# A change to a kernel

A Trainium2 kernel in raw Bass. Each change is traced through the code before it is run; then its result is given, and at the end why.

## The inputs

From the reference program:

~~~python
D_MODEL = 1024
BATCH = 1
SEQ = 256
DEPTH = 2
HEAD_DIM = 64
N_HEADS_MOBA = 4
N_HEADS_FOX = 4
N_HEADS_MLA = 4
N_HEADS_DIL = 4
W_MOBA = N_HEADS_MOBA * HEAD_DIM
W_FOX = N_HEADS_FOX * HEAD_DIM
W_DIL = N_HEADS_DIL * HEAD_DIM
MOBA_BLOCK = 256
MOBA_TOPK = 3
MOBA_Q_CHUNK = 64
Q_BLOCK = 128
MLA_Q_RANK = 192
MLA_KV_RANK = 128
MLA_NOPE_DIM = 64
MLA_ROPE_DIM = 32
MLA_V_DIM = 64
MLA_Q_UP = N_HEADS_MLA * (MLA_NOPE_DIM + MLA_ROPE_DIM)
MLA_KV_UP = N_HEADS_MLA * (MLA_NOPE_DIM + MLA_V_DIM)
W_MLA = N_HEADS_MLA * MLA_V_DIM
DILATED_CONFIGS = ((128, 1), (512, 4), (2048, 16))
ROPE_THETA = 10000.0
RMS_EPS = 1e-6
D_FF = -(-8 * D_MODEL // (3 * 256)) * 256
IN_SIZES = (3 * W_MOBA, 3 * W_FOX, N_HEADS_FOX, MLA_Q_RANK, MLA_KV_RANK, MLA_ROPE_DIM, 3 * W_DIL)
D_IN = 3 * W_MOBA + 3 * W_FOX + N_HEADS_FOX + MLA_Q_RANK + MLA_KV_RANK + MLA_ROPE_DIM + 3 * W_DIL
MIX_WIDTH = W_MOBA + W_FOX + W_MLA + W_DIL
CHUNK = 64
D_FF_2 = 2816
CONV_W = D_MODEL
CONV_K = 3
def setup_inputs(seed=0):
    out = dict(first_inputs(seed))
    for name, value in second_inputs(seed + 1).items():
        if name != "x":
            out[name + "_2"] = value
    return out
def setup_inputs(seed=0):
    import zlib
    import numpy as np
    out = dict(_drawn_inputs(seed))
    spreads = {}
    factors = {'g_mla_q': 8.0,
     'g_mla_kv': 5.022,
     'ffn1_post_2': 3.288,
     'b_gate_2': 26.604,
     'b_pool_group_2': 8.0,
     'pool_scale_2': 2.949,
     'ffn2_pre_2': 2.682,
     'ffn2_post_2': 3.986}
    for name, (base, spread) in spreads.items():
        noise = np.random.default_rng([zlib.crc32(name.encode()), seed]).standard_normal(out[name].shape)
        drawn = base * np.exp(spread * noise) if base else spread * noise
        out[name] = __import__('jax').numpy.asarray(drawn.astype(out[name].dtype))
    for name, factor in factors.items():
        out[name] = (out[name] * factor).astype(out[name].dtype)
    return out
~~~

## The kernel

This version passes the check below. Parts that the changes do not touch are left out, as marked.

~~~python
from contextlib import ExitStack
import numpy as np
import concourse.bass as bass
from concourse import mybir
F32 = mybir.dt.float32
F32R = mybir.dt.float32r
BF16 = mybir.dt.bfloat16
I32 = mybir.dt.int32
ALU = mybir.AluOpType
ACT = mybir.ActivationFunctionType
AX_X = mybir.AxisListType.X
P = 128
S = 256
DM = 1024
NK = DM // P
DFF = 2816
FC = 256
NJ = DFF // FC
LAYERS = 2
H = 4
HD = 64
ROPE_D = 32
QR, KVR = 192, 128
QRH = QR // 2
EPS = 1e-6
NEG = 1.0e30
ROPE_THETA = 10000.0
WINDOWS = (2, 4, 8, 16)
C_MOBA, C_FOX = 0, 3 * H * HD
C_FG = 2 * 3 * H * HD
C_CQ = C_FG + H
C_CKV = C_CQ + QR
C_KR = C_CKV + KVR
C_DIL = C_KR + ROPE_D
D_IN = C_DIL + 3 * H * HD
NC1 = D_IN // 512
REM = D_IN - 512 * NC1
IN2 = 6 * DM
NC2 = IN2 // 512
SLOTS = 3
UNIT = 2048
SM_KV, SM_Q = NK * REM, NK * REM + 512
SLOTW = SM_Q + 2 * 384
U_IN, U_SMALL, U_OUT, U_FFN, U1 = 0, 10, 11, 15, 48
V_FFN1, V_IN, V_PG, V_PO, V_CO, V_WO, V_FFN2, U2 = 0, 33, 57, 60, 64, 68, 72, 105
BASE2 = LAYERS * U1
assert U1 % SLOTS == 0 and U2 % SLOTS == 0
PIECES = [(0, 0), (0, 1), (1, 0), (1, 1)]
def at(l, n, k):
    return l * n + k
class Unit:
    def __init__(self, base, per, l, k, i=0, step=0):
        self.slot = (base + k) % SLOTS
        self.done = l * per + i * step + (base + k + 1)
        self.turns = l * (per // SLOTS) + i * (step // SLOTS) + ((base + k) // SLOTS + 1)
def first_units(l):
    return lambda k, i=0, step=0: Unit(0, U1, l, k, i, step)
def second_units(l):
    return lambda k, i=0, step=0: Unit(BASE2, U2, l, k, i, step)
def build(nc, A, out):
    with ExitStack() as ctx:
        def sb(name, shape, dt=F32):
            return ctx.enter_context(nc.sbuf_tensor(name, shape, dt))
        def sem(name):
            return ctx.enter_context(nc.semaphore(name))
        Dp = ctx.enter_context(nc.psum_tensor("Dp", [P, 2048], F32))
        Gp = ctx.enter_context(nc.psum_tensor("Gp", [P, 1024], F32))
        Tp = ctx.enter_context(nc.psum_tensor("Tp", [P, 1024], F32))
        def D(t, c, n=512):
            return Dp[:, (2 * t + c) * 512:(2 * t + c) * 512 + n]
        def G(t, n=512):
            return Gp[:, t * 512:t * 512 + n]
        def T(b, n=512, p=P):
            return Tp[0:p, b * 512:b * 512 + n]
        def chunk_bank(c, t, n=512):
            return G(t, n) if c % 3 == 2 else D(c % 3, t, n)
# ... lines 77 to 86 left out
        stage = sb("stage", [P, 2, 512])
# ... lines 88 to 90 left out
        gp = [sb(f"gp{i}", [P, DM]) for i in range(3)]
# ... lines 92 to 107 left out
        Z = sb("Z", [P, 14592])
# ... lines 109 to 111 left out
        ssy, sy, rsy = st[:, 8:12], st[:, 12:14], st[:, 14:16]
# ... lines 113 to 137 left out
        def quarter(c, off):
            return z2[:, c, off:off + DM].rearrange("p (k s) -> p k s", k=4)
# ... lines 140 to 142 left out
        unit_used = sem("unit_used")
        x_loaded = sem("x_loaded")
        x_ready = sem("x_ready")
# ... lines 146 to 155 left out
        class Use:
            def __init__(self, base, per, idx):
                self.base, self.per, self.idx = base, per, idx
            def round(self, l):
                return l * self.per + (self.base + self.idx)
        class Turn(Use):
            def __init__(self, sems, *use):
                Use.__init__(self, *use)
                self.turned, self.gained, self.hi, self.lo, self.squared, self.mean, self.rstd = sems
        class Ffn(Use):
            def __init__(self, sems, *use):
                Use.__init__(self, *use)
                self.gu, self.silu, self.f, self.turned, self.hi, self.lo, self.y = sems
        class Post(Use):
            def __init__(self, sems, *use):
                Use.__init__(self, *use)
                self.squared, self.sum, self.mean, self.rstd, self.scaled = sems
# ... lines 173 to 177 left out
            def __init__(self, n):
                self.t0, self.free0, self.free1 = sem(n + "_t0"), sem(n + "_free0"), sem(n + "_free1")
        p_in1, y_out1 = Proj("pin1"), sem("y_out1")
# ... lines 181 to 184 left out
        f_1 = Ffn(ffn_sems, 0, 1, 0)
        f_21, f_22 = (Ffn(ffn_sems, LAYERS, 2, i) for i in range(2))
        n_mix1, n_ffn1 = (Post(post_sems, 0, 2, i) for i in range(2))
        n_f21, n_mix2, n_f22 = (Post(post_sems, 2 * LAYERS, 3, i) for i in range(3))
        gains_in = [sem("gains_in1"), sem("gains_in2")]
        cur_ready = [sem("cur_ready1"), sem("cur_ready2")]
        fox_staged = sem("fox_staged")
        fg_dve, fg_act, fg_sum, fg_put = sem("fg_dve"), sem("fg_act"), sem("fg_sum"), sem("fg_put")
        ml_sq, ml_pool, ml_norm = sem("ml_sq"), sem("ml_pool"), sem("ml_norm")
        ml_turned, ml_hi, ml_lo = sem("ml_turned"), sem("ml_hi"), sem("ml_lo")
        ml_q, ml_out0, ml_out1, ml_rope = sem("ml_q"), sem("ml_out0"), sem("ml_out1"), sem("ml_rope")
        moba_rope, dil_rope = sem("moba_rope"), sem("dil_rope")
        qk_turned, q_out, k_out = sem("qk_turned"), sem("q_out"), sem("k_out")
        s_done, masked, maxed, neg_max = sem("s_done"), sem("masked"), sem("maxed"), sem("neg_max")
        p_ready, dil_p, recd = sem("p_ready"), sem("dil_p"), sem("recd")
        p_turned, pT_act, pT_dve = sem("p_turned"), sem("pT_act"), sem("pT_dve")
        o_done, o_norm = sem("o_done"), sem("o_norm")
        u_done, biased, sig_done = sem("u_done"), sem("biased"), sem("sig_done")
        pooled, d_hi, d_lo = sem("pooled"), sem("d_hi"), sem("d_lo")
        pg_0, yp_f, yp_hi, yp_lo = sem("pg_0"), sem("yp_f"), sem("yp_hi"), sem("yp_lo")
        ub_turned, ub_out = sem("ub_turned"), sem("ub_out")
        conv, cv_hi, cv_lo = sem("conv"), sem("cv_hi"), sem("cv_lo")
        y_po, y_co, y_wo = sem("y_po"), sem("y_co"), sem("y_wo")
        po_gated, co_gated, mixed = sem("po_gated"), sem("co_gated"), sem("mixed")
        def x1(l, k):
            return l * 8 + 4 * (k + 1)
        def x2(l, k):
            return l * 12 + (LAYERS * 8 + 4 * (k + 1))
        def kinds():
            def heads(c0):
                return [lambda t, h, c=c0 + 256 * j: z[:, t, c + HD * h:c + HD * (h + 1)] for j in range(2)]
            def vals(c0):
                return lambda t, h: z[:, t, c0 + 512 + HD * h:c0 + 512 + HD * (h + 1)]
            mq, mk = heads(C_MOBA)
            dq, dk = heads(C_DIL)
            fd = HD + 2
            md = HD + ROPE_D
            return [
                ("fox", fd, HD ** -0.5, lambda t, h: zq[:, t, h, 0:fd], lambda t, h: zk[:, t, h, 0:fd],
                 vals(C_FOX), causal, C_FOX),
                ("moba", HD, HD ** -0.5, mq, mk, vals(C_MOBA), causal, C_MOBA),
                ("dil", HD, HD ** -0.5, dq, dk, vals(C_DIL), dilm, C_DIL),
                ("mla", md, md ** -0.5, lambda t, h: zq[:, t, h, :], lambda t, h: zk[:, t, h, :],
                 lambda t, h: vm[:, t, h, :], causal, C_FOX + 256),
            ]
        KINDS = kinds()
        MIX_COLS = [C_MOBA, C_MOBA + 128, C_FOX, C_FOX + 128, C_FOX + 256, C_FOX + 384, C_DIL, C_DIL + 128]
        def scores_bank(n, qt):
            if qt == 0:
                v = D(0, n % 2)
            else:
                v = Dp[:, 1024:2048] if n % 2 == 0 else Gp[:, :]
            return v
        def scores_view(n, qt):
            return scores_bank(n, qt).rearrange("p (h s) -> p h s", h=H)
        def heads_out(n, qt):
            return scores_bank(n, qt)[:, 0:H * HD].rearrange("p (h d) -> p h d", h=H)
        block = ctx.enter_context(nc.Block())
        @block.sync
        def _(sp):
            sp.dma_start(x[:, :, :], A["x"].rearrange("a (t p) d -> p (a t) d", p=P)).then_inc(x_loaded, 16)
            def put(unit, parts):
                sp.wait_ge(split_done, unit.done)
                for dst, src in parts:
                    sp.dma_start(dst, src).then_inc(loaded[unit.slot], 16)
            def rows(w):
                return w.rearrange("l (k p) n -> l p k n", p=P)
            def project(units, k, w, l, h, cols, i=0, step=0):
                u = units(k, i, step)
                r = raw[u.slot][:, 0:UNIT].rearrange("p (k n) -> p k n", k=4)
                put(u, [(r[:, 2 * e:2 * e + 2, :], w[l, :, 4 * h + 2 * e:4 * h + 2 * e + 2, cols])
                        for e in range(2)])
            def gate_up(units, k, wg, wu, l, h, gcols, ucols, i=0, step=0):
                u = units(k, i, step)
                r = raw[u.slot][:, 0:UNIT].rearrange("p (k g n) -> p k g n", k=4, g=2)
                put(u, [(r[:, :, 0, :], wg[l, :, 4 * h:4 * h + 4, gcols]),
                        (r[:, :, 1, :], wu[l, :, 4 * h:4 * h + 4, ucols])])
            def down(units, k, w, l, j, i=0, step=0):
                u = units(k, i, step)
                r = raw[u.slot][:, 0:UNIT].rearrange("p (k n) -> p k n", k=2)
                put(u, [(r[:, e:e + 1, :], w[l, :, j, e:e + 1, :]) for e in range(2)])
            def swiglu(units, k0, wg, wu, wd, l, off):
                wdr = wd.rearrange("l (j k p) n -> l p j k n", p=P, k=2)
                for j in range(2):
                    for h in range(2):
                        gate_up(units, k0 + 2 * j + h, wg, wu, l, h, slice(FC * j, FC * j + FC),
                                slice(off + FC * j, off + FC * j + FC))
                down(units, k0 + 4, wdr, l, 0)
                with sp.Fori(0, NJ - 2, 1) as i:
                    for h in range(2):
                        gate_up(units, k0 + 5 + h, wg, wu, l, h, bass.ds(i * FC + 2 * FC, FC),
                                bass.ds(i * FC + (off + 2 * FC), FC), i, 3)
                    down(units, k0 + 7, wdr, l, i + 1, i, 3)
                down(units, k0 + 3 * NJ - 1, wdr, l, NJ - 1)
            w_in, w_out = rows(A["w_in"]), rows(A["w_out"])
            w_g, w_u = rows(A["w_gate"]), rows(A["w_up"])
            with sp.Fori(0, LAYERS, 1) as l:
# ... lines 282 to 285 left out
                u = units(U_SMALL)
                sp.wait_ge(split_done, u.done)
                sm = raw[u.slot]
                sp.dma_start(sm[:, 0:SM_KV].rearrange("p (k n) -> p k n", k=NK),
# ... lines 290 to 321 left out
            for k in range(2):
                u = second_units(LAYERS - 1)(U2 + k)
                sp.wait_ge(split_done, u.done)
                sp.sem_inc(loaded[u.slot], 32)
            sp.wait_ge(x_ready, x2(LAYERS - 1, 3))
            sp.dma_start(out.rearrange("a (t p) d -> p (a t) d", p=P), x[:, :, :]).then_inc(x_out, 16)
            sp.wait_ge(x_out, 16)
        @block.gpsimd
        def _(pool):
# ... lines 331 to 351 left out
            def pow_half(dst, src, n, ready, value, done):
                pool.wait_ge(ready, value)
                pool.tensor_tensor(dst, src, half[:, 0:n], ALU.pow).then_inc(done, 1)
            def input_rstd(l, tn):
                pool.wait_ge(tn.squared, at(tn.round(l), 2, 2))
                pool.sem_inc(waited_pool, 1)
                pool.tensor_scalar(ssx, ssx, 1.0 / DM, EPS, ALU.mult, ALU.add).then_inc(tn.mean, 1)
                pow_half(rsx, ssx, 2, tn.mean, at(tn.round(l), 1, 1), tn.rstd)
            def output_rstd(l, pn, weight):
                pool.wait_ge(pn.squared, at(pn.round(l), 4, 4))
                s4 = ssy.rearrange("p (t c) -> p t c", c=2)
                pool.tensor_tensor(sy, s4[:, :, 0], s4[:, :, 1], ALU.add).then_inc(pn.sum, 1)
                pool.wait_ge(pn.sum, at(pn.round(l), 1, 1))
                pool.sem_inc(waited_pool, 1)
                w = weight ** -2
                pool.tensor_scalar(sy, sy, w / DM, w * EPS, ALU.mult, ALU.add).then_inc(pn.mean, 1)
                pow_half(rsy, sy, 2, pn.mean, at(pn.round(l), 1, 1), pn.rstd)
            with pool.Fori(0, LAYERS, 1) as l:
                input_rstd(l, t_mix1)
                pool.dma_start(gp[0][:, :], A["g_post_mix"][l].partition_broadcast(P)).then_inc(gains_in[0], 16)
                pool.dma_start(gp[1][:, :], A["g_post_ffn"][l].partition_broadcast(P)).then_inc(gains_in[0], 16)
                pool.dma_start(gmla[:, 0:QR], A["g_mla_q"][l].partition_broadcast(P)).then_inc(gains_in[0], 16)
                pool.dma_start(gmla[:, QR:QR + KVR], A["g_mla_kv"][l].partition_broadcast(P)
# ... lines 375 to 390 left out
                pool.sem_inc(waited_pool, 1)
                pool.tensor_scalar(ssm[:, 0:2], ssm[:, 0:2], 1.0 / QR, EPS, ALU.mult, ALU.add).then_inc(ml_pool, 1)
                pool.tensor_scalar(ssm[:, 2:4], ssm[:, 2:4], 1.0 / KVR, EPS, ALU.mult, ALU.add
                                   ).then_inc(ml_pool, 1)
# ... lines 395 to 405 left out
                    def wide(table):
                        return table[:, t, :].unsqueeze(1).broadcast_to([P, 16, 32])
# ... lines 408 to 419 left out
            with pool.Fori(0, LAYERS, 1) as l:
                input_rstd(l, t_f21)
                for j, n in enumerate(("ffn1_post_2", "mix_post_2", "ffn2_post_2")):
                    pool.dma_start(gp[j][:, :], A[n][l].partition_broadcast(P)).then_inc(gains_in[1], 16)
                pool.dma_start(bgate, A["b_gate_2"][l].partition_broadcast(P)).then_inc(gains_in[1], 16)
                output_rstd(l, n_f21, 0.5)
# ... lines 426 to 441 left out
        def _(act):
            act.sem_inc(p_in1.free0, 3)
            act.sem_inc(p_in2.free0, 3)
            def split(u, small=False):
                act.wait_ge(loaded[u.slot], u.turns * 32)
                act.wait_ge(unit_used, u.done)
                if small:
                    nc.scalar.activation(whi[u.slot][0:QRH, SM_Q:SLOTW], raw[u.slot][0:QRH, SM_Q:SLOTW], ACT.Copy)
                n = SM_Q if small else UNIT
                nc.scalar.activation(whi[u.slot][:, 0:n], raw[u.slot][:, 0:n], ACT.Copy).then_inc(hi_done, 1)
            def split_part(u, n):
                act.wait_ge(loaded[u.slot], u.turns * 32)
                act.wait_ge(unit_used, u.done)
                nc.scalar.activation(whi[u.slot][:, 0:n], raw[u.slot][:, 0:n], ACT.Copy).then_inc(hi_done, 1)
            def hi_pieces(l, tn, dst, gained):
                for i, (c, t) in enumerate(PIECES):
                    act.wait_ge(tn.gained if gained else tn.turned, at(tn.round(l), 4, i + 1))
                    src = stage[:, i % 2, :] if gained else T(i % 2)
                    nc.scalar.activation(dst[:, 4 * c:4 * c + 4, P * t:P * t + P],
                                         src.rearrange("p (k s) -> p k s", k=4), ACT.Copy).then_inc(tn.hi, 1)
            def square_x(l, tn, xv):
                act.wait_ge(x_ready, xv)
                for t in range(2):
                    nc.scalar.activation(junk[:, 2 * t:2 * t + 2, :], x[:, t, :].rearrange("p (c n) -> p c n", c=2),
                                         ACT.Square, accum_out=ssx[:, t:t + 1]).then_inc(tn.squared, 1)
            def square_y(l, pn, y_wait):
                for i, (c, t) in enumerate(PIECES):
                    y_wait(act, i)
                    nc.scalar.activation(junk[:, i, :], D(t, c), ACT.Square,
                                         accum_out=ssy[:, 2 * t + c:2 * t + c + 1]).then_inc(pn.squared, 1)
            def swiglu(units, k0, l, f, tn):
                b = [units(k0 + 1)]
                act.wait_ge(tn.rstd, at(tn.round(l), 1, 1))
                def silu(j, ub):
                    for t in range(2):
                        if t == 0:
                            act.wait_ge(f.gu, f.round(l) * NJ + j + 1)
                        else:
                            act.wait_ge(unit_used, ub.done + SLOTS)
                        nc.scalar.activation(gate[:, t, :], G(t, FC), ACT.Silu, scale=rsx[:, t:t + 1]
                                             ).then_inc(f.silu, 1)
                def hi(j):
                    for t in range(2):
                        act.wait_ge(f.turned, f.round(l) * (2 * NJ) + j * 2 + (t + 1))
                        nc.scalar.activation(f_hi[:, :, P * t:P * t + P],
                                             T(t, 256).rearrange("p (k s) -> p k s", k=2), ACT.Copy
                                             ).then_inc(f.hi, 1)
                split(units(k0 + 2))
                silu(0, units(k0 + 1))
                split(units(k0 + 3))
                hi(0)
                split(units(k0 + 4))
                with act.Fori(0, NJ - 2, 1) as i:
                    silu(i + 1, units(k0 + 3, i, 3))
                    split(units(k0 + 5, i, 3))
                    split(units(k0 + 6, i, 3))
                    hi(i + 1)
                    split(units(k0 + 7, i, 3))
                silu(NJ - 1, units(k0 + 3 * NJ - 3))
                split(units(k0 + 3 * NJ - 1))
                hi(NJ - 1)
                split(units(k0 + 3 * NJ))
                split(units(k0 + 3 * NJ + 1))
            def y_of_ffn(units, k0, l, f):
                def wait(eng, i):
                    if i < 3:
                        eng.wait_ge(f.y, at(f.round(l), 3, i + 1))
                    else:
                        eng.wait_ge(unit_used, units(k0 + 3 * NJ - 1).done + SLOTS)
                return wait
            def y_of_proj(units, k0, l, y):
                def wait(eng, i):
                    if i % 2 == 0:
                        eng.wait_ge(y, at(l, 2, i // 2 + 1))
                    else:
                        eng.wait_ge(unit_used, units(k0 + i).done + SLOTS)
                return wait
            for k in range(2):
                split(first_units(0)(k))
            act.wait_ge(tab, 12)
            nc.scalar.activation(sinh[:, :, :], Z[:, 1024:1088].rearrange("p (t d) -> p t d", t=2), ACT.Sin
                                 ).then_inc(tab_act, 1)
            nc.scalar.activation(cosh[:, :, :], Z[:, 1088:1152].rearrange("p (t d) -> p t d", t=2), ACT.Sin
                                 ).then_inc(tab_act, 1)
            act.wait_ge(tab_act, 2)
            even = "p t (d e) -> p t d e"
            nc.scalar.activation(sinr[:, :, :], sinh[:, :, :].rearrange(even, e=2)[:, :, :, 0], ACT.Copy
                                 ).then_inc(tab_act, 1)
            nc.scalar.activation(cosr[:, :, :], cosh[:, :, :].rearrange(even, e=2)[:, :, :, 0], ACT.Copy
                                 ).then_inc(tab_act, 1)
            with act.Fori(0, LAYERS, 1) as l:
                units = first_units(l)
                hi_pieces(l, t_mix1, a_hi, True)
                square_x(l, t_mix1, x1(l, 0))
                for c in range(NC1):
                    if c == NC1 - 1:
                        act.wait_ge(short_loaded, at(l, 16, 16))
                    split(units(2 * c + 2), small=(2 * c + 2 == U_SMALL))
                    split(units(2 * c + 3))
                    if c == 0:
                        act.wait_ge(t_mix1.rstd, at(t_mix1.round(l), 1, 1))
                    act.wait_ge(p_in1.t0, at(l, 6, c + 1))
                    nc.scalar.activation(z[:, 0, 512 * c:512 * c + 512], chunk_bank(c, 0), ACT.Copy,
# ... lines 545 to 607 left out
            with act.Fori(0, LAYERS, 1) as l:
# ... lines 609 to 614 left out
                square_x(l, t_mix2, x2(l, 1))
                act.wait_ge(t_mix2.rstd, at(t_mix2.round(l), 1, 1))
                def chunk(c, i=0):
                    for e in range(2):
                        split(units(V_IN + 2 * c + 2 + e, i, 6))
                    act.wait_ge(p_in2.t0, l * NC2 + i * 3 + (c + 1))
                    cols = z2[:, 0, bass.ds(i * 1536 + 512 * c, 512)]
                    nc.scalar.activation(cols, chunk_bank(c, 0), ACT.Copy, scale=rsx[:, 0:1]).then_inc(p_in2.free0, 1)
# ... lines 623 to 671 left out
        def _(dve):
# ... lines 673 to 675 left out
            V = nc.vector
            def split(u, small=False):
                s = u.slot
                dve.wait_ge(hi_done, u.done)
                if small:
                    V.tensor_tensor(wlo[s][0:QRH, SM_Q:SLOTW], raw[s][0:QRH, SM_Q:SLOTW],
                                    whi[s][0:QRH, SM_Q:SLOTW].bitcast(F32), ALU.subtract)
                n = SM_Q if small else UNIT
                V.tensor_tensor(wlo[s][:, 0:n], raw[s][:, 0:n], whi[s][:, 0:n].bitcast(F32),
                                ALU.subtract).then_inc(split_done, 1)
            def split_part(u, n):
                s = u.slot
                dve.wait_ge(hi_done, u.done)
                V.tensor_tensor(wlo[s][:, 0:n], raw[s][:, 0:n], whi[s][:, 0:n].bitcast(F32),
                                ALU.subtract).then_inc(split_done, 1)
            def piece(buf, c, t):
                return buf[:, 4 * c:4 * c + 4, P * t:P * t + P]
            def lo_pieces(l, tn, hi, lo, gain):
                for i in range(5 if gain is not None else 4):
                    if gain is not None and i < 4:
                        c, t = PIECES[i]
                        dve.wait_ge(tn.turned, at(tn.round(l), 4, i + 1))
                        if i >= 2:
                            dve.wait_ge(tn.lo, at(tn.round(l), 4, i - 1))
                        V.tensor_tensor(stage[:, i % 2, :].rearrange("p (k s) -> p k s", k=4),
                                        T(i % 2).rearrange("p (k s) -> p k s", k=4),
                                        gain[:, 4 * c:4 * c + 4].unsqueeze(2).broadcast_to([P, 4, P]),
                                        ALU.mult).then_inc(tn.gained, 1)
                    j = i - 1 if gain is not None else i
                    if j >= 0:
                        c, t = PIECES[j]
                        src = stage[:, j % 2, :] if gain is not None else T(j % 2)
                        dve.wait_ge(tn.hi, at(tn.round(l), 4, j + 1))
                        V.tensor_tensor(piece(lo, c, t), src.rearrange("p (k s) -> p k s", k=4),
                                        piece(hi, c, t).bitcast(F32), ALU.subtract).then_inc(tn.lo, 1)
            def residual(l, pn, gains, xv):
                dve.wait_ge(pn.rstd, at(pn.round(l), 1, 1))
                for i in range(5):
                    if i < 4:
                        c, t = PIECES[i]
                        if i >= 2:
                            dve.wait_ge(x_ready, xv + (i - 1))
                        V.scalar_tensor_tensor(out=stage[:, i % 2, :], in0=D(t, c), scalar=rsy[:, t:t + 1],
                                               in1=gains[:, 512 * c:512 * c + 512], op0=ALU.mult, op1=ALU.mult
                                               ).then_inc(pn.scaled, 1)
                    if i >= 1:
                        c, t = PIECES[i - 1]
                        dve.wait_ge(pn.scaled, at(pn.round(l), 4, i))
                        xs = x[:, t, 512 * c:512 * c + 512]
                        V.tensor_tensor(xs, xs, stage[:, (i - 1) % 2, :], ALU.add).then_inc(x_ready, 1)
                dve.wait_ge(x_ready, xv + 4)
            def swiglu(units, k0, l, f, tn):
                dve.wait_ge(tn.rstd, at(tn.round(l), 1, 1))
                def mult(j):
                    for t in range(2):
                        dve.wait_ge(f.silu, f.round(l) * (2 * NJ) + j * 2 + (t + 1))
                        V.scalar_tensor_tensor(out=ffn[:, t, :], in0=G(t)[:, FC:2 * FC], scalar=rsx[:, t:t + 1],
                                               in1=gate[:, t, :], op0=ALU.mult, op1=ALU.mult).then_inc(f.f, 1)
                def lo(j):
                    for t in range(2):
                        dve.wait_ge(f.hi, f.round(l) * (2 * NJ) + j * 2 + (t + 1))
                        V.tensor_tensor(f_lo[:, :, P * t:P * t + P], T(t, 256).rearrange("p (k s) -> p k s", k=2),
                                        f_hi[:, :, P * t:P * t + P].bitcast(F32), ALU.subtract).then_inc(f.lo, 1)
                split(units(k0 + 2))
                mult(0)
                split(units(k0 + 3))
                lo(0)
                split(units(k0 + 4))
                with dve.Fori(0, NJ - 2, 1) as i:
                    mult(i + 1)
                    split(units(k0 + 5, i, 3))
                    split(units(k0 + 6, i, 3))
                    lo(i + 1)
                    split(units(k0 + 7, i, 3))
                mult(NJ - 1)
                split(units(k0 + 3 * NJ - 1))
                lo(NJ - 1)
                split(units(k0 + 3 * NJ))
                split(units(k0 + 3 * NJ + 1))
# ... lines 755 to 768 left out
            magic = 1.5 * 2.0 ** 23
            V.tensor_scalar(trn, ang, 1.0 / (2 * np.pi), magic, ALU.mult, ALU.add).then_inc(tab, 1)
            dve.wait_ge(tab, 3)
            V.tensor_scalar(trn, trn, magic, None, ALU.subtract).then_inc(tab, 1)
# ... lines 773 to 785 left out
            dve.wait_ge(tab, 9)
            V.tensor_scalar(cred, cred, -1.0, float(np.pi / 2), ALU.mult, ALU.add).then_inc(tab, 3)
            def masks(l):
                low, ok = scratch[3].bitcast(I32), scratch[4]
# ... lines 790 to 792 left out
                for j, dil in enumerate((4, 16)):
# ... lines 794 to 796 left out
                    dve.wait_ge(mask_step, at(l, n, 4 + 3 * j))
                    V.tensor_tensor(dilc[:, :], dilc[:, :], dilm[:, :], ALU.add).then_inc(mask_step, 1)
                    dve.wait_ge(mask_step, at(l, n, 5 + 3 * j))
                V.tensor_tensor(dilc[:, :], dilc[:, :], ok, ALU.mult).then_inc(mask_step, 1)
                dve.wait_ge(mask_step, at(l, n, 9))
                V.tensor_scalar(dilm[:, :], dilc[:, :], 1.0, -1.0, ALU.min, ALU.add).then_inc(mask_step, 1)
                V.tensor_scalar(causal[:, :], ok, NEG, -NEG, ALU.mult, ALU.add).then_inc(mask_step, 1)
                dve.wait_ge(mask_step, at(l, n, 11))
                V.tensor_scalar(dilm[:, :], dilm[:, :], NEG, None, ALU.mult).then_inc(mask_step, 1)
# ... lines 806 to 833 left out
            with dve.Fori(0, LAYERS, 1) as l:
# ... lines 835 to 839 left out
                for c in range(NC1):
                    split(units(2 * c + 2), small=(2 * c + 2 == U_SMALL))
                    split(units(2 * c + 3))
                    if c == 0:
                        dve.wait_ge(t_mix1.rstd, at(t_mix1.round(l), 1, 1))
                    dve.wait_ge(unit_used, units(2 * c + 1).done + SLOTS)
                    V.tensor_scalar(z[:, 1, 512 * c:512 * c + 512], chunk_bank(c, 1), rsx[:, 1:2], None,
                                    ALU.mult).then_inc(p_in1.free1, 1)
# ... lines 848 to 859 left out
                V.tensor_tensor(fg[0], z[:, :, C_FG:C_FG + H], bfor[:, :].unsqueeze(1).broadcast_to([P, 2, H]),
                                ALU.add).then_inc(fg_dve, 1)
                dve.wait_ge(fg_dve, at(l, 5, 1))
                V.scalar_tensor_tensor(out=fg[1], in0=fg[0], scalar=-1.0, in1=fg[0], op0=ALU.mult, op1=ALU.max
                                       ).then_inc(fg_dve, 1)
                dve.wait_ge(fg_act, at(l, 2, 1))
                V.tensor_scalar(fg[4], fg[2], 1.0, None, ALU.add).then_inc(fg_dve, 1)
                dve.wait_ge(ml_pool, at(l, 4, 4))
                for j, (c0, w, g0) in enumerate(((C_CQ, QR, 0), (C_CKV, KVR, QR))):
# ... lines 869 to 880 left out
                V.tensor_scalar(zk[:, :, :, HD + 1], cum, -HD ** 0.5, None, ALU.mult).then_inc(fg_put, 1)
                def rotate(c0, tmps, done):
                    for t in range(2):
                        flat = z[:, t, c0:c0 + 512].rearrange("p (h d) -> p h d", d=32)
                        V.tensor_tensor(tmps[t].rearrange("p (h d) -> p h d", d=32), flat,
                                        sinh[:, t, :].unsqueeze(1).broadcast_to([P, 16, 32]), ALU.mult
                                        ).then_inc(done, 1)
                        V.tensor_tensor(flat, flat, cosh[:, t, :].unsqueeze(1).broadcast_to([P, 16, 32]),
                                        ALU.mult).then_inc(done, 1)
                    for t in range(2):
                        dve.wait_ge(done, at(l, 8, 2 * t + 2))
                        v = z[:, t, c0:c0 + 512].rearrange("p (h e d) -> p h e d", e=2, d=32)
                        w = tmps[t].rearrange("p (h e d) -> p h e d", e=2, d=32)
                        V.tensor_tensor(v[:, :, 0, :], v[:, :, 0, :], w[:, :, 1, :], ALU.subtract).then_inc(done, 1)
                        V.tensor_tensor(v[:, :, 1, :], v[:, :, 1, :], w[:, :, 0, :], ALU.add).then_inc(done, 1)
                def rotate_latent():
                    tm = rt_mla.rearrange("p (a t h d) -> p a t h d", a=2, t=2, h=H)
                    ck = cosr[:, :, :]
                    sk = sinr[:, :, :]
                    def bc(a):
                        return a.unsqueeze(2).broadcast_to([P, 2, H, 16])
# ... lines 902 to 907 left out
                    V.tensor_tensor(qa, qa, tm[:, 1], ALU.subtract).then_inc(ml_rope, 1)
                    V.tensor_tensor(qb, qb, tm[:, 0], ALU.add).then_inc(ml_rope, 1)
                    ka, kb = z[:, :, C_KR:C_KR + 16], z[:, :, C_KR + 16:C_KR + 32]
                    dve.wait_ge(ml_rope, at(l, 13, 6))
# ... lines 912 to 916 left out
                    V.tensor_tensor(ka, ka, tm[:, 1, :, 0, :], ALU.subtract).then_inc(ml_rope, 1)
                    V.tensor_tensor(kb, kb, tm[:, 0, :, 0, :], ALU.add).then_inc(ml_rope, 1)
                    dve.wait_ge(ml_rope, at(l, 13, 12))
                    V.tensor_copy(zk[:, :, :, HD:HD + ROPE_D],
                                  z[:, :, C_KR:C_KR + ROPE_D].unsqueeze(2).broadcast_to([P, 2, H, ROPE_D])
                                  ).then_inc(ml_rope, 1)
                def latent():
# ... lines 924 to 930 left out
                    V.tensor_copy(zq[:, 1, :, :], G(1, 384).rearrange("p (h d) -> p h d", h=H)).then_inc(ml_out1, 1)
                    dve.wait_ge(unit_used, units(U_SMALL).done + SLOTS)
                    kv = T(1).rearrange("p (h e d) -> p h e d", h=H, e=2)
                    V.tensor_copy(zk[:, 1, :, 0:HD], kv[:, :, 0, :]).then_inc(ml_out1, 1)
# ... lines 935 to 938 left out
                def attend(n):
                    if n < 4:
# ... lines 941 to 945 left out
                        for qt in range(2):
# ... lines 947 to 949 left out
                            V.scalar_tensor_tensor(
                                out=pr, in0=scores_view(n, qt), scalar=scale,
                                in1=mask[:, S - nk:S].unsqueeze(1).broadcast_to([P, H, nk]),
                                op0=ALU.mult, op1=ALU.add).then_inc(masked, 1)
                            dve.wait_ge(masked, at(l, 8, 2 * n + qt + 1))
                            V.tensor_reduce(mx[:, 4 * qt:4 * qt + 4], pr, AX_X, ALU.max).then_inc(maxed, 1)
# ... lines 956 to 972 left out
                        dve.wait_ge(p_ready, at(l, 8, 2 * n + 2))
                        if KINDS[n][0] == "dil":
                            for qt in range(2):
                                nk = P * (qt + 1)
                                pr = probs[n % 2][qt]
                                V.tensor_tensor(pr, pr, dilc[:, S - nk:S].unsqueeze(1).broadcast_to([P, H, nk]),
                                                ALU.mult).then_inc(dil_p, 1)
                            for qt in range(2):
                                dve.wait_ge(dil_p, at(l, 4, qt + 1))
                                V.tensor_reduce(sums[:, 4 * qt:4 * qt + 4], probs[n % 2][qt], AX_X, ALU.add
                                                ).then_inc(dil_p, 1)
                            dve.wait_ge(dil_p, at(l, 4, 4))
                        if n >= 1:
                            dve.wait_ge(o_norm, at(l, 8, 2 * n))
                        V.reciprocal(rec, sums).then_inc(recd, 1)
                        dve.wait_ge(recd, at(l, 4, n + 1))
                rotate(C_MOBA, rt, moba_rope)
                attend(0)
                latent()
                for n in range(1, 5):
                    attend(n)
                lo_pieces(l, t_att, b_hi, b_lo, None)
                for k in range(2, 6):
                    split(units(U_OUT + k))
                residual(l, n_mix1, gp[0], x1(l, 0))
                lo_pieces(l, t_ffn1, a_hi, a_lo, cur[:, 8:16])
                swiglu(units, U_FFN, l, f_1, t_ffn1)
                residual(l, n_ffn1, gp[1], x1(l, 1))
            with dve.Fori(0, LAYERS, 1) as l:
                units = second_units(l)
                for dst, src, n in ((0, 16, 8), (8, 48, 8), (16, 64, 8), (24, 80, 24), (48, 128, 8), (56, 144, 8)):
                    V.tensor_copy(cur[:, dst:dst + n], prm[:, bass.ds(l * n + src, n)]).then_inc(cur_ready[1], 1)
                dve.wait_ge(cur_ready[1], at(l, 6, 6))
                lo_pieces(l, t_f21, a_hi, a_lo, cur[:, 0:8])
                swiglu(units, V_FFN1, l, f_21, t_f21)
                dve.wait_ge(gains_in[1], at(l, 64, 64))
                residual(l, n_f21, gp[0], x2(l, 0))
                lo_pieces(l, t_mix2, a_hi, a_lo, cur[:, 8:16])
                def chunk(c, i=0):
                    for e in range(2):
                        split(units(V_IN + 2 * c + 2 + e, i, 6))
                    if c == 0:
                        dve.wait_ge(t_mix2.rstd, at(t_mix2.round(l), 1, 1))
                    dve.wait_ge(unit_used, units(V_IN + 2 * c + 1, i, 6).done + SLOTS)
                    V.tensor_scalar(z2[:, 1, bass.ds(i * 1536 + 512 * c, 512)], chunk_bank(c, 1),
                                    rsx[:, 1:2], None, ALU.mult).then_inc(p_in2.free1, 1)
                def convolve(c, s):
                    src, dst, bg = quarter(c, 2 * DM), quarter(c, 0), quarter(c, DM)
                    if s:
                        dve.wait_ge(conv, at(l, 8, 4 * c + s))
                    for k in range(4):
                        kk = 4 * c + k
                        tap = 24 + 8 * (2 - s) + kk
                        if s == 0:
                            ins = V.tensor_scalar(dst[:, k, :], src[:, k, :], cur[:, tap:tap + 1], None, ALU.mult)
                        elif s < 3:
                            ins = V.scalar_tensor_tensor(
                                out=dst[:, k, s:S], in0=src[:, k, 0:S - s], scalar=cur[:, tap:tap + 1],
                                in1=dst[:, k, s:S], op0=ALU.mult, op1=ALU.add)
                        else:
                            ins = V.tensor_tensor(dst[:, k, :], dst[:, k, :], bg[:, k, :], ALU.mult)
# ... lines 1034 to 1051 left out
                for g in range(4):
                    if g == 0:
                        dve.wait_ge(pg_0, at(l, 1, 1))
                    else:
                        dve.wait_ge(unit_used, units(V_PG + g - 1).done + SLOTS)
                    for m in range(2):
                        k = 2 * g + m
# ... lines 1059 to 1073 left out
                for c in range(2):
# ... lines 1075 to 1077 left out
                    for t in range(2):
                        if t == 0:
                            dve.wait_ge(y_po, at(l, 2, c + 1))
                        else:
                            dve.wait_ge(unit_used, units(V_PO + 2 * c + 1).done + SLOTS)
                        zs = z2[:, t, 5 * DM + 512 * c:5 * DM + 512 * c + 512]
                        V.tensor_tensor(zs, D(t, c), zs, ALU.mult).then_inc(po_gated, 1)
                split(units(V_PO + 7))
                for c in range(2):
                    split(units(V_PO + 8 + c))
                    for t in range(2):
                        if t == 0:
                            dve.wait_ge(y_co, at(l, 2, c + 1))
                        else:
                            dve.wait_ge(unit_used, units(V_CO + 2 * c + 1).done + SLOTS)
                        i = 2 * c + t
                        zs = z2[:, t, 4 * DM + 512 * c:4 * DM + 512 * c + 512]
                        V.tensor_tensor(zs, D(t, c), zs, ALU.mult).then_inc(co_gated, 1)
                        dve.wait_ge(co_gated, at(l, 4, i + 1))
                        V.tensor_tensor(zs, zs, z2[:, t, 5 * DM + 512 * c:5 * DM + 512 * c + 512], ALU.add
                                        ).then_inc(mixed, 1)
                lo_pieces(l, t_gated, b_hi, b_lo, None)
                for k in range(2, 6):
                    split(units(V_WO + k))
                residual(l, n_mix2, gp[1], x2(l, 1))
                lo_pieces(l, t_f22, a_hi, a_lo, cur[:, 16:24])
                swiglu(units, V_FFN2, l, f_22, t_f22)
                residual(l, n_f22, gp[2], x2(l, 2))
        @block.tensor
        def _(pe):
            pe.sem_inc(unit_used, SLOTS)
            mm = nc.tensor.matmul
            def three(o, hi, lo, wh, wl, start, stop):
                mm(o, hi, wh, start=start, stop=False)
                mm(o, hi, wl, start=False, stop=False)
                return mm(o, lo, wh, start=False, stop=stop)
            def ready(u):
                pe.wait_ge(split_done, u.done + SLOTS)
            def turn(l, tn, src, src_ready, gained):
                for i, (c, t) in enumerate(PIECES):
                    src_ready(i)
                    if i >= 2:
                        pe.wait_ge(tn.gained if gained else tn.lo, at(tn.round(l), 4, i - 1))
                    for k in range(4):
                        ins = nc.tensor.transpose(T(i % 2)[:, P * k:P * k + P], src(4 * c + k, t), ident[:, :])
                    ins.then_inc(tn.turned, 1)
            def turn_x(l, tn, xv):
                def src_ready(i):
                    pe.wait_ge(x_ready, xv - 3 + i)
                turn(l, tn, lambda k, t: x[:, t, P * k:P * k + P], src_ready, True)
            def half_chunk(u, h, bank, hi, lo, lo_wait, n, t0_done, stop=True):
                ready(u)
                for t in range(2):
# ... lines 1131 to 1140 left out
                    if t == 1:
                        ins.then_inc(unit_used, 1)
            def project(units, k0, l, hi, lo, lo_wait, y, free=None):
                for c in range(2):
                    if free is not None:
                        free(c)
                    for h in range(2):
                        half_chunk(units(k0 + 2 * c + h), h, lambda t: D(t, c), hi, lo,
                                   lo_wait if c == 0 else None, 512, y)
            def pieces_lo(l, tn):
                return lambda h, t: pe.wait_ge(tn.lo, at(tn.round(l), 4, 2 * h + t + 1))
            def swiglu(units, k0, l, f, tn):
                def gate_up(j, ua, ub, first=False):
                    for h, u in enumerate((ua, ub)):
                        ready(u)
                        for t in range(2):
                            if first:
                                pe.wait_ge(tn.lo, at(tn.round(l), 4, 2 * h + t + 1))
                            elif h == 0:
                                pe.wait_ge(f.f, f.round(l) * (2 * NJ) + j * 2 + (t - 1))
                            for k in range(4):
                                kk = 4 * h + k
                                ts, ws = slice(P * t, P * t + P), slice(512 * k, 512 * k + 512)
                                ins = three(G(t), a_hi[:, kk, ts], a_lo[:, kk, ts], whi[u.slot][:, ws],
                                            wlo[u.slot][:, ws], kk == 0, kk == NK - 1)
                            if t == 1:
                                ins.then_inc(unit_used, 1)
                            elif h == 1:
                                ins.then_inc(f.gu, 1)
                def turn_f(j):
                    for t in range(2):
                        pe.wait_ge(f.f, f.round(l) * (2 * NJ) + j * 2 + (t + 1))
                        for k in range(2):
                            ins = nc.tensor.transpose(T(t)[:, P * k:P * k + P], ffn[:, t, P * k:P * k + P],
                                                      ident[:, :])
                        ins.then_inc(f.turned, 1)
                def down(j, u, start):
                    ready(u)
                    for t in range(2):
                        pe.wait_ge(f.lo, f.round(l) * (2 * NJ) + j * 2 + (t + 1))
                        for k in range(2):
                            for c in range(2):
                                ts, ws = slice(P * t, P * t + P), slice(DM * k + 512 * c, DM * k + 512 * c + 512)
                                st_ = start and k == 0
                                for a, w, s in ((f_hi, whi, st_), (f_hi, wlo, False), (f_lo, whi, False)):
                                    ins = mm(D(t, c), a[:, k, ts], w[u.slot][:, ws], start=s, stop=False,
                                             skip_group_check=True)
                    ins.then_inc(unit_used, 1)
                gate_up(0, units(k0), units(k0 + 1), first=True)
                turn_f(0)
                gate_up(1, units(k0 + 2), units(k0 + 3))
                down(0, units(k0 + 4), True)
                turn_f(1)
                with pe.Fori(0, NJ - 2, 1) as i:
                    gate_up(i + 2, units(k0 + 5, i, 3), units(k0 + 6, i, 3))
                    down(i + 1, units(k0 + 7, i, 3), False)
                    turn_f(i + 2)
                u = units(k0 + 3 * NJ - 1)
                ready(u)
                pe.wait_ge(f.lo, at(f.round(l), 2 * NJ, 2 * NJ))
                for i, (c, t) in enumerate(PIECES):
                    for k in range(2):
                        ts, ws = slice(P * t, P * t + P), slice(DM * k + 512 * c, DM * k + 512 * c + 512)
                        for a, w, s in ((f_hi, whi, 0), (f_hi, wlo, 0), (f_lo, whi, k == 1)):
                            ins = mm(D(t, c), a[:, k, ts], w[u.slot][:, ws], start=False, stop=bool(s),
                                     skip_group_check=True)
                    ins.then_inc(f.y if i < 3 else unit_used, 1)
            pe.wait_ge(con, 2)
            pe.wait_ge(par_loaded, 9 * 16)
# ... lines 1210 to 1212 left out
            with pe.Fori(0, LAYERS, 1) as l:
# ... lines 1214 to 1225 left out
                for t in range(2):
                    for k in range(NK):
                        ts, ws = slice(P * t, P * t + P), slice(REM * k, REM * k + REM)
                        ins = three(chunk_bank(NC1, t, REM), a_hi[:, k, ts], a_lo[:, k, ts], whi[u.slot][:, ws],
                                    wlo[u.slot][:, ws], k == 0, k == NK - 1)
                    ins.then_inc(p_in1.t0 if t == 0 else s_done, 1)
                pe.wait_ge(fg_dve, at(l, 5, 5))
                mm(T(0)[:, 0:4], upper[:, 0, :], fg[0][:, 0, :], start=True, stop=True)
# ... lines 1234 to 1260 left out
                def scores(n):
                    dq = KINDS[n][1]
                    for qt in range(2):
                        pe.wait_ge(q_out, at(l, 8, 2 * n + qt + 1))
                        pe.wait_ge(k_out, at(l, 8, 2 * n + qt + 1))
                        if n >= 2:
                            pe.wait_ge(o_norm, at(l, 8, 2 * (n - 2) + qt + 1))
                        for h in range(H):
                            ins = mm(scores_view(n, qt)[:, h, :], qT[0:dq, h, P * qt:P * qt + P],
                                     kT[0:dq, h, 0:P * (qt + 1)], start=True, stop=True)
                        ins.then_inc(s_done, 1)
# ... lines 1272 to 1337 left out
                def chunk(c, i=0):
                    pe.wait_ge(p_in2.free0, l * NC2 + i * 3 + (c + 1))
                    pe.wait_ge(p_in2.free1, l * NC2 + i * 3 + (c + 1))
                    for h in range(2):
                        half_chunk(units(V_IN + 2 * c + h, i, 6), h, lambda t: chunk_bank(c, t), a_hi, a_lo,
                                   pieces_lo(l, t_mix2) if c == 0 else None, 512, p_in2.t0)
# ... lines 1344 to 1392 left out
                def po_left(c):
                    pe.wait_ge(po_gated, at(l, 4, 2 * c + 2))
# ... lines 1395 to 1400 left out
_INS = ["x", "positions", "w_in", "b_forget", "g_mla_q", "w_mla_q_up", "g_mla_kv", "w_mla_kv_up", "w_out",
# ... lines 1402 to 1405 left out
def kernel(**inputs):
# ... lines 1407 to 1410 left out
    for name in _INS:
        a = np.ascontiguousarray(inputs[name])
        arrays[f"in_{name}"] = a
        args[name] = nc.dram_tensor(f"in_{name}", a.shape, mybir.dt.from_np(a.dtype), kind="ExternalInput").ap()
    out = nc.dram_tensor("out_x", (1, S, DM), F32, kind="ExternalOutput").ap()
# ... lines 1416 to 1419 left out
~~~

## The check

Each version is built for the chip and then run in the instruction-level simulator with its race detector on. The run must end, and the outputs must be finite and agree with the reference within bounds. A version can fail by a data race, a semaphore race, a deadlock, NaN or inf, wrong values, a read of memory that it has not written, or a refusal by the build. The simulator fills memory that was never written with NaN and refuses most reads of bytes that still belong to an earlier tile.

## Change 1, to the kernel above

~~~diff
--- before.py
+++ after.py
@@ -210,6 +210,8 @@
             return l * 8 + 4 * (k + 1)
         def x2(l, k):
             return l * 12 + (LAYERS * 8 + 4 * (k + 1))
+        def yg(i):
+            return Z[:, 512 * i:512 * i + 512]
         def kinds():
             def heads(c0):
                 return [lambda t, h, c=c0 + 256 * j: z[:, t, c + HD * h:c + HD * (h + 1)] for j in range(2)]
@@ -709,20 +711,15 @@
                         V.tensor_tensor(piece(lo, c, t), src.rearrange("p (k s) -> p k s", k=4),
                                         piece(hi, c, t).bitcast(F32), ALU.subtract).then_inc(tn.lo, 1)
             def residual(l, pn, gains, xv):
+                for i, (c, t) in enumerate(PIECES):
+                    dve.wait_ge(pn.squared, at(pn.round(l), 4, i + 1))
+                    V.tensor_tensor(yg(i), D(t, c), gains[:, 512 * c:512 * c + 512], ALU.mult).then_inc(pn.scaled, 1)
+                dve.wait_ge(pn.scaled, at(pn.round(l), 4, 4))
                 dve.wait_ge(pn.rstd, at(pn.round(l), 1, 1))
-                for i in range(5):
-                    if i < 4:
-                        c, t = PIECES[i]
-                        if i >= 2:
-                            dve.wait_ge(x_ready, xv + (i - 1))
-                        V.scalar_tensor_tensor(out=stage[:, i % 2, :], in0=D(t, c), scalar=rsy[:, t:t + 1],
-                                               in1=gains[:, 512 * c:512 * c + 512], op0=ALU.mult, op1=ALU.mult
-                                               ).then_inc(pn.scaled, 1)
-                    if i >= 1:
-                        c, t = PIECES[i - 1]
-                        dve.wait_ge(pn.scaled, at(pn.round(l), 4, i))
-                        xs = x[:, t, 512 * c:512 * c + 512]
-                        V.tensor_tensor(xs, xs, stage[:, (i - 1) % 2, :], ALU.add).then_inc(x_ready, 1)
+                for i, (c, t) in enumerate(PIECES):
+                    xs = x[:, t, 512 * c:512 * c + 512]
+                    V.scalar_tensor_tensor(out=xs, in0=yg(i), scalar=rsy[:, t:t + 1], in1=xs, op0=ALU.mult,
+                                           op1=ALU.add).then_inc(x_ready, 1)
                 dve.wait_ge(x_ready, xv + 4)
             def swiglu(units, k0, l, f, tn):
                 dve.wait_ge(tn.rstd, at(tn.round(l), 1, 1))
~~~

### Trace

1. The hunks in order.
 - Hunk 1 adds `yg(i)`, a view of `Z` columns 512i to 512i+511. For i = 0..3 it covers columns 0..2047 on 128 partitions.
 - Hunk 2 rewrites `residual`. First, a loop over `PIECES` waits on `pn.squared`, multiplies `D(t, c)` by the gains into `yg(i)` and increments `pn.scaled`.
 - Then come waits on `pn.scaled` and `pn.rstd`. A second loop computes `yg(i) * rsy + x` in place in `x` and increments `x_ready`.
 - `stage` drops out of `residual`, as do the inner waits on `x_ready` and the per-piece waits on `pn.scaled`. Five rounds use it: `n_mix1`, `n_ffn1`, `n_f21`, `n_mix2`, `n_f22`.

2. Is `yg` in range and legal? The largest column is 2047 and `Z` has 14592 columns, so it stays inside. The multiply has one PSUM input, `D(t, c)`, and one SBUF input, `gains`; the Trainium skill allows at most one PSUM tensor input on VectorE. The second op has two SBUF inputs, `yg(i)` and `xs`, both starting at partition 0, so in the same quadrant. `rsy[:, t:t + 1]` is a [P, 1] scalar. All widths are 512 and no memory is added.

3. Can the first loop read a bank before it is complete? `square_y` does `y_wait(act, i)`, then reads `D(t, c)` and increments `pn.squared`. DVE waits for 4r+i+1, with r the round.
 - For r = 0 the values are 1, 2, 3, 4. Round 5 gives 21..24. One engine makes these increments in issue order, and each fires at completion.
 - Value i+1 therefore means that ACT has finished reading piece i, and ACT itself waited for PE's piece.

4. Can two engines meet in one PSUM bank? `PIECES` gives banks 0, 2, 1, 3 by `2 * t + c`. When DVE reads bank 0 after value 1, ACT may read bank 2.
 - For the FFN, PE's last loop goes piece by piece and increments after both k, so PE is then in later banks only.
 - For a projection, `y` counts one t = 0 completion per c, and `unit_used` of the h = 1 unit covers t = 1. The inside of `half_chunk` is partly left out, but `y_of_proj` relies on those marks and ACT already reads on them.
 - The old `residual` read only after `rstd`, hence after all four squares. The new start is earlier, but each piece waits for its own square, so no shared bank follows.

5. Is `pn.scaled` counted properly? It gets four increments per round. After round 0 it is 4; in round 4 the wait is for 20. The single wait at 4r+4 precedes every read of `yg`, so DVE's write-then-read carries a semaphore, which the Trainium skill asks for on one engine.

6. Which orderings vanish with the removed waits? The old `x_ready` wait for i >= 2 protected reuse of `stage`; there are now four separate buffers, so none is reused within a round. The per-piece `scaled` wait is replaced by the total. The final `dve.wait_ge(x_ready, xv + 4)` stays, so the next round's `yg` writes follow this round's reads.

7. Do the `x_ready` consumers still see the right piece? `turn_x` waits on `xv - 3 + i`. For l = 0, n_mix1 passes `xv` = 4 and its increments make 5, 6, 7, 8 in `PIECES` order, so x1(0, 1) = 8 closes that round. Each piece updates `x[:, t, 512c:512c+512]` as before. Earlier readers of `x` are `square_x` and the transposes; the new x write sits behind projection or FFN results derived from those and behind `rstd`.

8. Are the gains loaded before the earlier reads? `n_f21` has `dve.wait_ge(gains_in[1], at(l, 64, 64))` directly before `residual`, covering the four DMAs (64 increments). In the first loop the `gains_in[0]` wait is in omitted lines. `pn.rstd` comes from Pool arithmetic and is not a DMA completion wait, so moving it removed no gain guarantee. The next layer reloads `gp` only after `input_rstd`, which depends on `square_x` and hence on the finished `x_ready`.

9. Who else owns `Z` columns 0..2047? The table code reads columns 1024..1151 through ACT before the loops and is finished long before the first residual. `z` and `z2` hold projection data, with exact offsets in omitted lines.
 - In n_mix1 the mixed columns of `z` have been transposed before the projection results exist, since `lo_pieces` waited on the turned pieces.
 - In n_mix2 the same holds for `z2` and `t_gated`; conv and pool products were consumed by earlier projections.
 - At n_ffn1, n_f21 and n_f22 neither projection buffer awaits a later read.

10. Do later writers of `z` overtake `yg` reads? ACT writes `z[:, 0, ...]` only after `t_mix1.rstd`, and `z2` chunks only after `t_mix2.rstd`. Both follow `square_x`, which waits for all four `x_ready` increments, thus for every `yg` read.

11. Could `f_hi`, `f_lo`, `b_hi` or `b_lo` be views of those columns? PE still reads them for pieces 1..3 while DVE may write `yg(0)`, so an alias there would be a data race. Likewise `bgate`, loaded before n_f21 and read after it, would be destroyed. Their allocations are left out. `bgate` must live alongside `z2`, whose two halves of 6144 take 12288 columns of `Z`; the remaining 2304 could hold it, but at which end is not printed. If `junk` were there, its piece i is written by the very square that DVE waits for. No printed line establishes an overlap.

12. Does the wait order lock up? Before each `residual`, DVE runs its remaining `split` calls; ACT's matching splits precede its `square_y`. Pool still waits only for `pn.squared` and needs nothing from the new first loop. No cycle arises.

13. Are the values the same? The old result is (y·rs·g)+x and the new one (y·g)·rs+x, differing only in fp32 rounding. `stage` is then free for `lo_pieces`, which fills it through its own waits.

14. Weighing: printed semaphores, banks and counts all close. The riskiest new access is `yg(0)`, written while PE and ACT still work on later pieces; `dve.wait_ge(pn.squared, at(pn.round(l), 4, i + 1))` closes the PSUM side, while the `Z` layout leaves some doubt. The forecast is a pass, with a data race on an unseen alias as the main alternative.

Verdict before the run: it passes the check (chance of passing: 77 in 100).

### Result

The version passed the check. It also gave the right result on a Trainium2 chip.

## Why change 1 passed

A near version failed with a data race:

~~~text
PsumBankConflict: PSUM bank conflict (core 0): DVE READ(Dp) and the earlier Activation READ(Dp) both use PSUM bank 0, partitions 0-31, and nothing orders them: the earlier instruction is Activation instruction #98 and engine DVE is only synchronized with Activation instructions through #97.
Prior Instruction I-1477 : ACT Activation wait:S[y_out1]>=R[Activation_tmp_1195] out=[dt.bfloat16@inner_set:[[2048, 128], [1, 512]], dt.float32@st_set+8:[[96, 128], [1, 1]]] in=[dt.float32@Dp_set:[[2048, 128], [1, 512]], 0, 1, 0] func=ActivationFunctionType.Square  update:S[post_squared]++1
[cut]
~~~

From that version to this one (the hunks that bear on the fault; 4 others are left out):

~~~diff
--- before.py
+++ after.py
@@ -711,7 +711,7 @@
                         V.tensor_tensor(piece(lo, c, t), src.rearrange("p (k s) -> p k s", k=4),
                                         piece(hi, c, t).bitcast(F32), ALU.subtract).then_inc(tn.lo, 1)
-            def residual(l, pn, gains, xv, y_wait):
+            def residual(l, pn, gains, xv):
                 for i, (c, t) in enumerate(PIECES):
-                    y_wait(dve, i)
+                    dve.wait_ge(pn.squared, at(pn.round(l), 4, i + 1))
                     V.tensor_tensor(yg(i), D(t, c), gains[:, 512 * c:512 * c + 512], ALU.mult).then_inc(pn.scaled, 1)
                 dve.wait_ge(pn.scaled, at(pn.round(l), 4, 4))
@@ -992,8 +992,8 @@
                 for k in range(2, 6):
                     split(units(U_OUT + k))
-                residual(l, n_mix1, gp[0], x1(l, 0), y_of_proj(units, U_OUT, l, y_out1))
+                residual(l, n_mix1, gp[0], x1(l, 0))
                 lo_pieces(l, t_ffn1, a_hi, a_lo, cur[:, 8:16])
                 swiglu(units, U_FFN, l, f_1, t_ffn1)
-                residual(l, n_ffn1, gp[1], x1(l, 1), y_of_ffn(units, U_FFN, l, f_1))
+                residual(l, n_ffn1, gp[1], x1(l, 1))
             with dve.Fori(0, LAYERS, 1) as l:
                 units = second_units(l)
~~~

The most exposed place is the early read of `D(t, c)`. Previously `dve.wait_ge(pn.rstd, at(pn.round(l), 1, 1))` stood before any such read, and `rstd` follows all four squares. The change moves the gain multiply ahead of it, so DVE reads a bank while ACT is still squaring pieces. `dve.wait_ge(pn.squared, at(pn.round(l), 4, i + 1))` keeps them apart: ACT increments `pn.squared` when it finishes piece i, so DVE enters a bank only after ACT has left it. The banks, `2 * t + c`, run 0, 2, 1, 3.

The near version called `y_wait(dve, i)` there, built for the first mix by `y_of_proj(units, U_OUT, l, y_out1)`. That is the wait ACT itself uses: it shows that PE has finished, and releases both readers together. The message names ACT's Square, waiting on `y_out1` and updating `post_squared`, against a DVE read of bank 0; DVE knew ACT only through #97, not #98. The DVE instruction is cut off; likely it is the `yg(0)` multiply.

The rule comes from the message and the Trainium skill's PSUM page: two engines in one bank and quadrant collide, reads against reads included. The near version on a chip: not run.

The trace in hindsight. Steps 3 and 4 decided it: one square per bank, then the DVE read. Their numbers recount: 4r+i+1 gives 21..24 for round 5, and the banks are 0, 2, 1, 3.

Step 12 is false in "Pool still waits only for `pn.squared`": `output_rstd` also waits on `pn.sum` and `pn.mean`, both incremented by Pool, so no cycle follows.

Step 9 is false in "since `lo_pieces` waited on the turned pieces": for `t_att` and `t_gated` the gain is `None`, so `lo_pieces` waits on `tn.hi` only. The order still holds, because `hi_pieces` on ACT waits on `tn.turned` before it increments `tn.hi`.

Step 1's "Five rounds use it" counts calls: over two layers the five calls make ten rounds, 0 to 9.

Steps 9, 11 and 12 rested partly on left-out lines. The simulator pass leaves no detected race from step 11's feared aliases of `f_hi`, `f_lo`, `b_hi` or `b_lo`, and the values were right in both runs. The message puts the Square's output, `junk`, in `inner_set` as bfloat16, so the doubt about `junk` in `Z` closes for the near version.

To carry over. When a VectorE read of a PSUM bank is moved ahead of a wait that also covered ScalarE's read of that bank, check that the new wait counts ScalarE's completion on that piece; a wait on the matmul alone releases both readers at once.
